# Multi-mixer residual network: gated convolution, local attention, long convolution, retention, FFN

A Trainium2 kernel in Tile, and a series of changes to it. Each change is traced through the code, then its result is given.

The residual stream stays in SBUF as eight [128, 272] tiles `x`, and each part projects a copy of it scaled by the norm's gains, multiplies the projections by the inverse root, mixes, and adds the result back in `residual`. Weights arrive as a stream of [128, 1024] chunks: `touch` loads them by DMA from the sync queue ahead of use, and ScalarE and VectorE split each into a high and a low F32R tile, so that `proj` sums three matmuls per k-tile in a PSUM `acc`. Norms square and sum on ScalarE and GpSimd, reduce over partitions with a matmul of ones, and form the inverse root from `Ln`, `Exp` and one Newton step. The local attention runs pairs of heads through score, softmax and output stages; the long convolution multiplies spectra made by DFT matmuls. Tiles of one tag share that tag's slots, and the waits between engines follow from which tiles each instruction reads and writes.

## The inputs

The reference program's inputs, by name, type and shape:

~~~text
x: float32 [1, 256, 1024]
norm_mix_g: float32 [4, 1024]
norm_ffn_g: float32 [4, 1024]
a_w_in: float32 [2, 1024, 3072]
a_conv_w: float32 [2, 3, 1024]
a_w_out: float32 [2, 1024, 1024]
b_w_qkv: float32 [1, 1024, 3072]
b_q_norm_g: float32 [1, 64]
b_k_norm_g: float32 [1, 64]
b_rpb: float32 [1, 16, 15, 31]
b_w_out: float32 [1, 1024, 1024]
c_w_in: float32 [1, 1024, 3072]
c_short_w: float32 [1, 3, 3072]
c_short_b: float32 [1, 3072]
c_f_w1: float32 [1, 33, 64]
c_f_b1: float32 [1, 64]
c_f_w2: float32 [1, 64, 64]
c_f_b2: float32 [1, 64]
c_f_w3: float32 [1, 64, 4096]
c_f_freq: float32 [1, 64]
c_f_skip: float32 [1, 2, 1024]
c_w_out: float32 [1, 1024, 1024]
f_w13: float32 [4, 1024, 5632]
f_w2: float32 [4, 2816, 1024]
meta_tokens_2: float32 [16, 1024]
norm_mix_w_2: float32 [1, 1024]
w_in_2: float32 [1, 1024, 5792]
ret_decay_fwd_2: float32 [1, 8]
ret_decay_bwd_2: float32 [1, 8]
ret_gn_w_2: float32 [1, 1024]
w_ret_out_2: float32 [1, 1024, 1024]
mla_q_norm_w_2: float32 [1, 384]
w_uq_2: float32 [1, 384, 768]
mla_kv_norm_w_2: float32 [1, 256]
w_uk_2: float32 [1, 256, 512]
w_uv_2: float32 [1, 256, 512]
w_mla_out_2: float32 [1, 512, 1024]
w_o_2: float32 [1, 1024, 1024]
norm_ffn_w_2: float32 [1, 1024]
w_ffn_gate_2: float32 [1, 1024, 2816]
w_ffn_up_2: float32 [1, 1024, 2816]
w_ffn_down_2: float32 [1, 2816, 1024]
norm_final_w_2: float32 [1024]
~~~

## The kernel

This version passes the check below. Parts that the changes do not touch are left out, as marked.

~~~python
import math
from contextlib import ExitStack
import numpy as np
import concourse.bass as bass
import concourse.tile as tile
from concourse import mybir
F32 = mybir.dt.float32
F32R = mybir.dt.float32r
AF = mybir.ActivationFunctionType
ALU = mybir.AluOpType
AX = mybir.AxisListType
PSUM = bass.MemoryType.PSUM
P = 128
T = 256
M = 16
TM = T + M
D = 1024
KD = D // P
FF = 2816
KF = FF // P
CH = 1024
EPS = 1e-6
GN_EPS = 1e-5
NEG = -1.0e30
R = np.arange
def stream_plan(parts):
    plan = []
    def add(name, mat, layer, cols, nk):
        plan.append((name, mat, layer, np.asarray(cols), nk))
    def ffn(i):
        for j in range(KF):
            add(f"g{i}_{j}", "f_w13", i, j * P + R(P), KD)
            add(f"u{i}_{j}", "f_w13", i, FF + j * P + R(P), KD)
        for m in range(KD):
            add(f"d{i}_{m}", "f_w2", i, m * P + R(P), KF)
    def outp(name, mat, layer, nk=KD):
        for m in range(KD):
            add(f"{name}_{m}", mat, layer, m * P + R(P), nk)
    def mixer_a(i, ia):
        for j in range(KD):
            for s, nm in ((1, "c"), (2, "u"), (0, "b")):
                add(f"a{i}{nm}_{j}", "a_w_in", ia, s * D + j * P + R(P), KD)
        outp(f"ao{i}", "a_w_out", ia)
    def mixer_b():
        for half in range(2):
            add(f"bv_{half}", "b_w_qkv", 0, 2 * D + half * 512 + R(512), KD)
            for j in range(half * 4, half * 4 + 4):
                add(f"bq_{j}", "b_w_qkv", 0, j * P + R(P), KD)
                add(f"bk_{j}", "b_w_qkv", 0, D + j * P + R(P), KD)
        outp("bo", "b_w_out", 0)
    def mixer_c():
        for j in range(KD):
            for s, nm in ((0, "v"), (1, "x1"), (2, "x2")):
                add(f"c{nm}_{j}", "c_w_in", 0, s * D + j * P + R(P), KD)
        outp("co", "c_w_out", 0)
# ... lines 56 to 102 left out
PARTS = ("a00", "f0", "b", "f1", "c", "f2", "a31", "f3", "s")
# ... lines 104 to 119 left out
VEC = {}
# ... lines 121 to 126 left out
NVEC = _n
def pack_vecs(inp):
    v = np.zeros((P, NVEC), np.float32)
    def put(name, a):
        v[:a.shape[0], VEC[name]:VEC[name] + a.shape[1]] = a
    def feat(a):
        return a.reshape(-1, P).T
# ... lines 134 to 145 left out
    put("bq", np.tile(inp["b_q_norm_g"].reshape(64, 1), (2, 1)))
    put("bk", np.tile(inp["b_k_norm_g"].reshape(64, 1), (2, 1)))
    put("df", np.tile(inp["ret_decay_fwd_2"].reshape(1, 8), (P, 1)))
    put("db", np.tile(inp["ret_decay_bwd_2"].reshape(1, 8), (P, 1)))
# ... lines 150 to 153 left out
CST = {"ident": 0, "ones": 128, "blk": 256, "center": 384, "perm": 512,
       "cosE": 0, "cosO": 128, "sinE": 256, "sinO": 384,
       "icE": 512, "isE": 640, "icO": 768, "isO": 896}
NCST = 640
NDFT = 1024
TAB = {"qcos": 0, "qsin": 256, "kcos": 512, "ksin": 784, "ctab": 1056, "krtab": 1312,
       "p1": 1584, "p2": 1984}
NTAB = 2384
# ... lines 162 to 180 left out
    def ang(pos, dim):
        half = dim // 2
        inv = (np.float32(10000.0) ** (-np.arange(half, dtype=np.float32) / np.float32(half)))
        a = pos.astype(np.float32)[:, None] * inv[None, :].astype(np.float32)
        return a.astype(np.float64).T
# ... lines 186 to 207 left out
def hyena_consts():
    seq = 256
    f = np.float32
    t = np.linspace(0.0, 1.0, seq).astype(f)[:, None]
    bands = np.linspace(1e-4, 15, 16).astype(f)
    ang = (f(2.0 * math.pi) * np.arange(seq, dtype=f)[:, None] / f(seq) * bands).astype(f)
    z = np.concatenate([t, np.cos(ang.astype(np.float64)), -np.sin(ang.astype(np.float64))], axis=-1)
    lt = math.log(1e-2)
    deltas = np.abs(np.linspace(lt / 1.5, lt / 0.3, D)).astype(f)
    dec = np.exp((-t * deltas).astype(np.float64))
    dec = dec.reshape(P, 2, D)
    return np.ascontiguousarray(z.T.astype(f)), np.ascontiguousarray(dec.astype(f))
def na_tables():
    t = np.arange(T)
    col, row = t // 4, t % 4
    start = np.clip(col - 8, 0, 48)
    kc = col[None, :]
    valid = (kc >= start[:, None]) & (kc < start[:, None] + 16)
    dr = row[None, :] - row[:, None] + 7
    dc = np.clip(col[None, :] - col[:, None] + 15, 0, 30)
    return valid, dr, dc
def pack_bias(rpb):
    valid, dr, dc = na_tables()
    pad = np.full((16, 15, 32), np.float32(NEG), np.float32)
    pad[:, :, :31] = rpb[0]
    dc = np.where(valid, dc, 31)
    full = pad[:, dr, dc]
    a, b = full[:, :128, 0:160], full[:, 128:, 96:256]
    return np.ascontiguousarray(np.stack([a, b], axis=2).reshape(16, P, 320))
class Body:
    def __init__(self, ctx, tc, a, plan, parts):
# ... lines 239 to 241 left out
        pool = lambda name, bufs, **k: ctx.enter_context(tc.tile_pool(name=name, bufs=bufs, **k))
# ... lines 243 to 246 left out
        self.np = pool("np", 2)
        self.pa = pool("pa", 4, space=PSUM)
        self.px = pool("px", 4, space=PSUM)
        self.pos = 0
        self.ei = 0
        self.loaded = 0
        self.split = 0
        self.nch = a["w"].shape[0]
        self.st, self.hi, self.lo = {}, {}, {}
    def _load(self, c):
        t = self.wst.tile([P, CH], F32, tag="wst", name=f"wst{c}")
        self.nc.sync.dma_start(t, self.a["w"][c])
        self.st[c] = t
    def _split(self, c):
        h = self.whi.tile([P, CH], F32R, tag="whi", name=f"whi{c}")
        l = self.wlo.tile([P, CH], F32R, tag="wlo", name=f"wlo{c}")
        s = self.st.pop(c)
        self.nc.scalar.copy(h, s)
        self.nc.vector.tensor_tensor(l, s, h.bitcast(F32), ALU.subtract)
        self.hi[c], self.lo[c] = h, l
    def touch(self, c):
        while self.loaded < min(self.nch, c + 4):
            self._load(self.loaded)
            self.loaded += 1
        while self.split < min(self.nch, c + 3):
            self._split(self.split)
            self.split += 1
    def weights(self, name, width=P):
        e = self.plan[self.ei]
        assert e[0] == name, (e[0], name)
        assert len(e[3]) == width
        self.ei += 1
        for k in range(e[4]):
            c, o = divmod(self.pos, CH)
            self.pos += width
            self.touch(c)
            yield k, self.hi[c][:, o:o + width], self.lo[c][:, o:o + width]
    def acc(self, n=T):
        t = self.pa.tile([P, 512], F32, tag="acc", name="acc")
        return t[:, :n]
    def aux(self, shape=None):
        t = self.px.tile([P, 512], F32, tag="aux", name="aux")
        return t
    def proj(self, name, xh, xl, n=T):
        acc = self.acc(n)
        nk = self.plan[self.ei][4]
        mm = self.nc.tensor.matmul
        for k, wh, wl in self.weights(name):
            mm(acc, wh, xh[k][:, :n], start=k == 0, stop=False)
            mm(acc, wh, xl[k][:, :n], start=False, stop=False)
            mm(acc, wl, xh[k][:, :n], start=False, stop=k == nk - 1)
        return acc
    def vec(self, name, i=0, n=1, p0=0, p1=P):
        o = VEC[name] + i
        return self.vecs[p0:p1, o:o + n]
    def cst(self, name, n=P):
        o = CST[name]
        src = self.dft if name[0] in "cis" and name not in ("center", "ident") else self.cs
        return src[:, o:o + n]
    def tab(self, name, n, p0=0, p1=P):
        o = TAB[name]
        return self.tb[p0:p1, o:o + n]
    def tmp(self, tag, shape=(P, TM), dt=F32, bufs=None):
        kw = {"bufs": bufs} if bufs else {}
        return self.tp.tile(list(shape), dt, tag=tag, name=tag, **kw)
    def ntmp(self, tag):
        return self.np.tile([P, TM], F32, tag=tag, name=tag)
    def setup(self):
        nc, a = self.nc, self.a
        self.vecs = self.cp.tile([P, NVEC], F32, tag="vecs", name="vecs")
        self.cs = self.cp.tile([P, NCST], F32, tag="cs", name="cs")
        self.x = []
        nc.sync.dma_start(self.vecs, a["vecs"])
        for k in range(KD):
            self.x.append(self.cp.tile([P, TM], F32, tag=f"x{k}", name=f"x{k}"))
        for k in range(KD):
            nc.sync.dma_start(self.x[k][:, :T], a["xt"][k * P:(k + 1) * P, :])
            nc.sync.dma_start(self.x[k][:, T:TM], a["mt"][k * P:(k + 1) * P, :])
        nc.sync.dma_start(self.cs, a["cs"])
        self.xh = [self.cp.tile([P, TM], F32R, tag=f"xh{k}", name=f"xh{k}") for k in range(KD)]
        self.xl = [self.cp.tile([P, TM], F32R, tag=f"xl{k}", name=f"xl{k}") for k in range(KD)]
        self.eps = self.cp.tile([P, 2], F32, tag="eps", name="eps")
        nc.gpsimd.memset(self.eps[:, 0:1], EPS)
        nc.gpsimd.memset(self.eps[:, 1:2], GN_EPS)
    def splitop(self, src, hi, lo, g=None, eng=None):
        nc = self.nc
        if g is None:
            nc.scalar.copy(hi, src)
            nc.vector.tensor_tensor(lo, src, hi.bitcast(F32), ALU.subtract)
        else:
            nc.scalar.activation(hi, src, AF.Copy, scale=g)
            nc.vector.scalar_tensor_tensor(lo, src, g, hi.bitcast(F32), ALU.mult, ALU.subtract)
    def begin_norm(self, gname, gi, n=T, perm=False, split=True):
        self.nrm = dict(g=gname, gi=gi, n=n, perm=perm, split=split)
        self.sq = None
    def feed_norm(self, k):
        nc, q = self.nc, self.nrm
        n = q["n"]
        src = self.x[k][:, :n]
        if q["perm"]:
            src = src.rearrange("p (r c) -> p c r", r=4)
            v = lambda t: t[:, :n].rearrange("p (c r) -> p c r", r=4)
        else:
            v = lambda t: t[:, :n]
        if q["split"]:
            self.splitop(src, v(self.xh[k]), v(self.xl[k]), self.vec(q["g"], q["gi"] * KD + k))
        s = self.ntmp("sq")
        nc.scalar.activation(v(s), src, AF.Square)
        if self.sq is None:
            self.sq = s
        else:
            t = self.ntmp("sqs")
            nc.gpsimd.tensor_tensor(t[:, :n], self.sq[:, :n], s[:, :n], ALU.add)
            self.sq = t
    def rsqrt(self, src, out, scale, eps, n, p1=P, preload=False):
        nc = self.nc
        t = self.ntmp("rs_t")[:p1, :n]
        y = self.ntmp("rs_y")[:p1, :n]
        b = self.ntmp("rs_b")[:p1, :n]
        nc.scalar.activation(t, src, AF.Identity, scale=scale, bias=self.eps[:p1, eps:eps + 1])
        if preload:
            nc.scalar.preload_act_table_set("natural_log_exp_and_others")
        nc.scalar.activation(b, t, AF.Ln)
        nc.scalar.activation(y, b, AF.Exp, scale=-0.5)
        nc.scalar.activation(b, y, AF.Square)
        nc.vector.tensor_tensor(b, b, t, ALU.mult)
        nc.vector.scalar_tensor_tensor(b, b, -3.0, y, ALU.add, ALU.mult)
        nc.scalar.activation(out, b, AF.Copy, scale=-0.5)
    def end_norm(self):
        n = self.nrm["n"]
        ss = self.aux()
        self.nc.tensor.matmul(ss[:, :n], self.cst("ones"), self.sq[:, :n], start=True, stop=True)
        rb = self.ntmp("rb")
        self.rsqrt(ss[:, :n], rb[:, :n], 1.0 / D, 0, n, preload=True)
        self.rb = rb
        return rb
    def residual(self, name, ops, nxt, perm=False):
        nc = self.nc
        oh, ol = ops
        if nxt:
            self.begin_norm(*nxt)
        for m in range(KD):
            acc = self.proj(f"{name}_{m}", oh, ol)
            x = self.x[m][:, :T]
            if perm:
                x = x.rearrange("p (r c) -> p r c", r=4)
                acc = acc.rearrange("p (c r) -> p r c", r=4)
            nc.vector.tensor_tensor(x, x, acc, ALU.add)
            if nxt:
                self.feed_norm(m)
        if nxt:
            self.end_norm()
    def op_tiles(self, n, width=T):
        oh = [self.tp.tile([P, width], F32R, tag=f"oh{k}", name=f"oh{k}", bufs=1) for k in range(n)]
        ol = [self.tp.tile([P, width], F32R, tag=f"ol{k}", name=f"ol{k}", bufs=1) for k in range(n)]
        return oh, ol
    def ffn(self, i, nxt):
        nc = self.nc
        oh, ol = self.op_tiles(KF)
        rb = self.rb[:, :T]
        for j in range(KF):
            ag = self.proj(f"g{i}_{j}", self.xh, self.xl)
            au = self.proj(f"u{i}_{j}", self.xh, self.xl)
            g = self.tmp("f_g")[:, :T]
            u = self.tmp("f_u")[:, :T]
            nc.vector.tensor_tensor(g, ag, rb, ALU.mult)
            nc.scalar.activation(g, g, AF.Silu)
            nc.vector.tensor_tensor(u, au, rb, ALU.mult)
            nc.vector.tensor_tensor(u, u, g, ALU.mult)
            self.splitop(u, oh[j], ol[j])
        self.residual(f"d{i}", (oh, ol), nxt)
    def conv3(self, out, src, w, b=None):
        nc = self.nc
        if b is None:
            nc.scalar.activation(out, src[:, 1:T + 1], AF.Copy, scale=w[1])
        else:
            nc.scalar.activation(out, src[:, 1:T + 1], AF.Identity, scale=w[1], bias=b)
        nc.vector.scalar_tensor_tensor(out, src[:, 0:T], w[0], out, ALU.mult, ALU.add)
        nc.vector.scalar_tensor_tensor(out, src[:, 2:T + 2], w[2], out, ALU.mult, ALU.add)
    def padded(self, tag):
        t = self.tmp(tag, (P, T + 2))
        self.nc.gpsimd.memset(t[:, 0:1], 0.0)
        self.nc.gpsimd.memset(t[:, T + 1:T + 2], 0.0)
        return t
    def mixer_a(self, i, ia, nxt):
        nc = self.nc
        oh, ol = self.op_tiles(KD)
        rb = self.rb[:, :T]
        rb2 = self.tmp("rb2")[:, :T]
        nc.gpsimd.tensor_tensor(rb2, rb, rb, ALU.mult)
        for j in range(KD):
            ac = self.proj(f"a{i}c_{j}", self.xh, self.xl)
            au = self.proj(f"a{i}u_{j}", self.xh, self.xl)
            ab = self.proj(f"a{i}b_{j}", self.xh, self.xl)
            cu = self.padded("a_cu")
            c = self.tmp("a_c")[:, :T]
            y = self.tmp("a_y")[:, :T]
            nc.vector.tensor_tensor(c, ac, rb2, ALU.mult)
            nc.vector.tensor_tensor(cu[:, 1:T + 1], c, au, ALU.mult)
            self.conv3(y, cu, [self.vec("aconv", (ia * 3 + s) * KD + j) for s in range(3)])
            b = self.tmp("a_b")[:, :T]
            nc.vector.tensor_tensor(b, ab, rb, ALU.mult)
            nc.vector.tensor_tensor(y, y, b, ALU.mult)
            self.splitop(y, oh[j], ol[j])
        self.residual(f"ao{i}", (oh, ol), nxt)
    def mixer_b(self, nxt):
        nc, mm = self.nc, self.nc.tensor.matmul
        oh, ol = self.op_tiles(KD)
        rb = self.rb[:, :T]
        rt = self.tmp("b_rt", (P, 2))
        for t in range(2):
            ps = self.aux()
            nc.tensor.transpose(ps[:, :P], rb[:, t * P:(t + 1) * P], self.cst("ident"))
            nc.scalar.copy(rt[:, t:t + 1], ps[:, 0:1])
        v = self.bpool.tile([P, 2, D], F32, tag="b_v", name="b_v", bufs=1)
        self.prest = [self.bpool.tile([P, 512], F32, tag=f"b_pr{i}", name=f"b_pr{i}", bufs=1) for i in range(2)]
        for t in self.prest:
            nc.gpsimd.memset(t, 0.0)
        qk, pp = {}, {}
        for j in range(KD + 2):
            if j < KD:
                if j % 4 == 0:
                    self.values(j // 4, v, rt)
                qk[j] = self.pair_qk(j, rb)
            if 0 <= j - 1 < KD:
                pp[j - 1] = self.pair_softmax(j - 1, *qk.pop(j - 1))
            if j - 2 >= 0:
                self.pair_out(j - 2, pp.pop(j - 2), v, oh[j - 2], ol[j - 2])
        self.residual("bo", (oh, ol), nxt, perm=True)
    def values(self, half, v, rt):
        nc, mm = self.nc, self.nc.tensor.matmul
        av = [self.pa.tile([P, 512], F32, tag="acc", name="acc") for _ in range(2)]
        for k, wh, wl in self.weights(f"bv_{half}", 512):
            for t in range(2):
                s = slice(t * P, (t + 1) * P)
                mm(av[t], self.xh[k][:, s], wh, start=k == 0, stop=False)
                mm(av[t], self.xh[k][:, s], wl, start=False, stop=False)
                mm(av[t], self.xl[k][:, s], wh, start=False, stop=k == KD - 1)
        for t in range(2):
            nc.scalar.activation(v[:, t, half * 512:(half + 1) * 512], av[t], AF.Copy, scale=rt[:, t:t + 1])
    def pair_qk(self, j, rb):
        nc, mm = self.nc, self.nc.tensor.matmul
        s = self.tmp("b_s", (P, 512))
        for i, nm in enumerate(("q", "k")):
            a = self.proj(f"b{nm}_{j}", self.xh, self.xl)
            nc.vector.tensor_tensor(s[:, i * T:(i + 1) * T], a, rb, ALU.mult)
        y = self.tmp("b_y", (P, 512))
        nc.scalar.activation(y, s, AF.Square)
        ss = self.aux()
        mm(ss, self.cst("blk"), y, start=True, stop=True)
        t = self.tmp("b_t", (P, 512))
        y = self.tmp("b_y", (P, 512))
        z = self.tmp("b_z", (P, 512))
        nc.vector.tensor_scalar(t, ss, 1.0 / 64, EPS, ALU.mult, ALU.add)
        nc.scalar.activation(z, t, AF.Ln)
        nc.scalar.activation(y, z, AF.Exp, scale=-0.5)
        nc.scalar.activation(z, y, AF.Square)
        nc.vector.tensor_tensor(z, z, t, ALU.mult)
        nc.vector.scalar_tensor_tensor(z, z, -3.0, y, ALU.add, ALU.mult)
        out = []
        for i, nm in enumerate(("q", "k")):
            c = slice(i * T, (i + 1) * T)
            o = self.tmp("b_" + nm, (P, T), bufs=3)
            nc.vector.scalar_tensor_tensor(o, s[:, c], self.vec("b" + nm), z[:, c], ALU.mult, ALU.mult)
            out.append(o)
        return out
    def pair_softmax(self, j, q, k):
        nc, mm = self.nc, self.nc.tensor.matmul
        pp = []
        for hh in range(2):
            h0 = hh * 64
            bias = self.bpool.tile([P, 320], F32, tag="b_bias", name="b_bias", bufs=3)
            nc.sync.dma_start(bias, self.a["bias"][2 * j + hh])
            ps = self.aux()
            for t in range(2):
                mm(ps[:, t * 160:(t + 1) * 160], q[h0:h0 + 64, t * P:(t + 1) * P],
                   k[h0:h0 + 64, t * 96:t * 96 + 160], start=True, stop=True)
            sc = self.bpool.tile([P, 2, 160], F32, tag="b_sc", name="b_sc", bufs=4)
            nc.vector.scalar_tensor_tensor(sc.rearrange("p t n -> p (t n)"), ps[:, :320], 0.125 / 4, bias,
                                           ALU.mult, ALU.add)
            st = self.bpool.tile([P, 8], F32, tag="b_st", name="b_st", bufs=4)
            nc.vector.tensor_reduce(st[:, 0:2], sc, AX.X, ALU.max, negate=True)
            for t in range(2):
                nc.scalar.activation(sc[:, t, :], sc[:, t, :], AF.Exp, bias=st[:, t:t + 1],
                                     accum_out=st[:, 2 + t:3 + t])
            nc.vector.reciprocal(st[:, 4:6], st[:, 2:4])
            for t in range(2):
                nc.vector.tensor_scalar(sc[:, t, :], sc[:, t, :], st[:, 4 + t:5 + t], None, ALU.mult)
            pp.append(sc)
        return pp
    def pair_out(self, j, pp, v, oh, ol):
        nc, mm = self.nc, self.nc.tensor.matmul
        big = self.aux()
        small = self.aux()
        for t in range(2):
            for hh in range(2):
                o = (t * 2 + hh) * P
                nc.tensor.transpose(big[:, o:o + P], pp[hh][:, t, 32 * t:32 * t + P], self.cst("ident"))
                r0 = 0 if t else P
                nc.tensor.transpose(small[:32, o:o + P], pp[hh][:, t, r0:r0 + 32], self.cst("ident"))
        pm = self.bpool.tile([P, 512], F32, tag="b_pm", name="b_pm", bufs=2)
        pr = self.prest[j % 2]
        nc.scalar.copy(pm, big)
        nc.scalar.copy(pr[0:32, 0:256], small[:32, 0:256])
        nc.scalar.copy(pr[96:128, 256:512], small[:32, 256:512])
        po = self.aux()
        for t in range(2):
            for hh in range(2):
                o = (t * 2 + hh) * P
                c0 = (2 * j + hh) * 64
                out = po[hh * 64:hh * 64 + 64, t * P:(t + 1) * P]
                mm(out, v[:, t, c0:c0 + 64], pm[:, o:o + P], start=True, stop=False)
                mm(out, v[:, 1 - t, c0:c0 + 64], pr[:, o:o + P], start=False, stop=True)
        self.splitop(po[:, :T], oh, ol)
    def sin(self, out, arg, n):
        nc = self.nc
        k = self.fp.tile([64, n], F32, tag="s_k", name="s_k")
        big = 12582912.0
        nc.vector.tensor_scalar(k, arg, float(1.0 / (2 * math.pi)), big, ALU.mult, ALU.add)
        nc.vector.tensor_scalar(k, k, big, None, ALU.subtract)
        c1 = 6.28125
        c2 = float(np.float32(0.0019340515136718750))
        c3 = float(2 * math.pi - c1 - c2)
        for c in (c1, c2, c3):
            nc.vector.scalar_tensor_tensor(arg, k, -c, arg, ALU.mult, ALU.add)
        pi = 3.1415925
        nc.vector.tensor_scalar(arg, arg, -pi, pi, ALU.max, ALU.min)
        nc.scalar.activation(out, arg, AF.Sin)
    def hyena_filters(self, hp, fp):
        nc, mm, a = self.nc, self.nc.tensor.matmul, self.a
        self.fp = fp
        self.dft = hp.tile([P, NDFT], F32, tag="dft", name="dft")
        nc.sync.dma_start(self.dft, a["dft"])
        zt = fp.tile([33, T], F32, tag="h_z", name="h_z", bufs=1)
        w1 = fp.tile([33, 64], F32, tag="h_w1", name="h_w1", bufs=1)
        w2 = fp.tile([64, 64], F32, tag="h_w2", name="h_w2", bufs=1)
        nc.sync.dma_start(zt, a["zt"])
        nc.sync.dma_start(w1, a["fw1"])
        nc.sync.dma_start(w2, a["fw2"])
        fr = self.vec("fr", p1=64)
        hid = None
        for w, b in ((w1, "b1"), (w2, "b2")):
            ps = self.aux()
            mm(ps[:64, :T], w, zt if hid is None else hid, start=True, stop=True)
            arg = fp.tile([64, T], F32, tag="h_arg", name="h_arg", bufs=2)
            nc.vector.tensor_scalar(arg, ps[:64, :T], self.vec(b, p1=64), fr, ALU.add, ALU.mult)
            hid = fp.tile([64, T], F32, tag="h_hid", name="h_hid", bufs=2)
            self.sin(hid, arg, T)
        self.H = {}
        CB = 256
        for n in range(2):
            hs = hp.tile([P, 2, D], F32, tag=f"hs{n}", name=f"hs{n}", bufs=1)
            hd = hp.tile([P, 2, D], F32, tag=f"hd{n}", name=f"hd{n}", bufs=1)
            self.H[n] = (hs, hd)
            for cb in range(D // CB):
                c = slice(cb * CB, (cb + 1) * CB)
                w3 = fp.tile([64, 2, CB], F32, tag="h_w3", name="h_w3")
                dec = fp.tile([P, 2, CB], F32, tag="h_dec", name="h_dec")
                nc.sync.dma_start(w3, a["fw3"][:, n, :, c])
                nc.sync.dma_start(dec, a["dec"][:, :, c])
                wsd = fp.tile([64, 2, CB], F32, tag="h_wsd", name="h_wsd")
                nc.vector.tensor_tensor(wsd[:, 0, :], w3[:, 0, :], w3[:, 1, :], ALU.add)
                nc.vector.tensor_tensor(wsd[:, 1, :], w3[:, 0, :], w3[:, 1, :], ALU.subtract)
                sd = []
                for par in range(2):
                    ps = self.aux()
                    mm(ps, hid[:, par::2], wsd.rearrange("p s c -> p (s c)"), start=True, stop=True)
                    f = fp.tile([P, 2, CB], F32, tag=f"h_f{par}", name=f"h_f{par}")
                    for s in range(2):
                        nc.vector.tensor_tensor(f[:, s, :], ps[:, s * CB:(s + 1) * CB], dec[:, par, :], ALU.mult)
                    if par == 0:
                        nc.gpsimd.memset(f[0:1, 1, :], 0.0)
                    sd.append(f)
                mx = []
                for par in range(2):
                    ab = fp.tile([P, 2, CB], F32, tag="h_ab", name="h_ab", bufs=2)
                    nc.scalar.activation(ab, sd[par], AF.Abs)
                    nc.vector.tensor_tensor(ab[:, 0, :], ab[:, 0, :], ab[:, 1, :], ALU.max)
                    mx.append(ab)
                nc.vector.tensor_tensor(mx[0][:, 0, :], mx[0][:, 0, :], mx[1][:, 0, :], ALU.add)
                ps = self.aux()
                mm(ps[:, :CB], self.cst("ones"), mx[0][:, 0, :], start=True, stop=True)
                inv = fp.tile([P, CB], F32, tag="h_inv", name="h_inv")
                nc.vector.reciprocal(inv, ps[:, :CB])
                pe, po = self.aux(), self.aux()
                for s, (ce, co) in enumerate((("cosE", "cosO"), ("sinE", "sinO"))):
                    mm(pe[:, s * CB:(s + 1) * CB], self.cst(ce), sd[0][:, s, :], start=True, stop=True)
                    mm(po[:, s * CB:(s + 1) * CB], self.cst(co), sd[1][:, s, :], start=True, stop=True)
                odd = fp.tile([P, 2, CB], F32, tag="h_odd", name="h_odd")
                nc.scalar.copy(odd.rearrange("p s c -> p (s c)"), po)
                pev = pe.rearrange("p (s c) -> p s c", s=2)
                nc.vector.tensor_tensor(hs[:, :, c], pev, odd, ALU.add)
                nc.vector.tensor_tensor(hd[:, :, c], pev, odd, ALU.subtract)
                for h in (hs, hd):
                    for s in range(2):
                        nc.vector.tensor_tensor(h[:, s, c], h[:, s, c], inv, ALU.mult)
    def long_conv(self, hp, us, n, g, gates, outs):
        nc, mm = self.nc, self.nc.tensor.matmul
        ps = self.aux()
        for i in range(2):
            for par in range(2):
                o = par * 256 + i * P
                nc.tensor.transpose(ps[:, o:o + P], us[i][:, par::2], self.cst("ident"))
        ut = hp.tile([P, 2, 256], F32, tag="l_ut", name="l_ut")
        nc.scalar.copy(ut.rearrange("p a c -> p (a c)"), ps)
        pe, po = self.aux(), self.aux()
        for s, (ce, co) in enumerate((("cosE", "cosO"), ("sinE", "sinO"))):
            mm(pe[:, s * 256:(s + 1) * 256], self.cst(ce), ut[:, 0, :], start=True, stop=True)
            mm(po[:, s * 256:(s + 1) * 256], self.cst(co), ut[:, 1, :], start=True, stop=True)
        odd = hp.tile([P, 512], F32, tag="l_odd", name="l_odd")
        nc.scalar.copy(odd, po)
        xs = hp.tile([P, 2, 2, 256], F32, tag="l_x", name="l_x", bufs=1)
        nc.vector.tensor_tensor(xs[:, 0].rearrange("p s c -> p (s c)"), pe, odd, ALU.add)
        nc.vector.tensor_tensor(xs[:, 1].rearrange("p s c -> p (s c)"), pe, odd, ALU.subtract)
        c = slice(g * 256, (g + 1) * 256)
        ys = hp.tile([P, 2, 2, 256], F32, tag="l_y", name="l_y", bufs=1)
        m = hp.tile([P, 2, 256], F32, tag="l_m", name="l_m")
# ... lines 664 to 670 left out
        yc = hp.tile([P, 2, 2, 256], F32, tag="l_yc", name="l_yc", bufs=1)
        nc.vector.tensor_tensor(yc[:, 0], ys[:, 0], ys[:, 1], ALU.add)
        nc.vector.tensor_tensor(yc[:, 1], ys[:, 0], ys[:, 1], ALU.subtract)
        for i in range(2):
            ps = self.aux()
            k = slice(i * P, (i + 1) * P)
            for par, (ic, is_) in enumerate((("icE", "isE"), ("icO", "isO"))):
                o = ps[:, par * P:(par + 1) * P]
                mm(o, yc[:, par, 0, k], self.cst(ic), start=True, stop=False)
                mm(o, yc[:, par, 1, k], self.cst(is_), start=False, stop=True)
            ch = 2 * g + i
            y = outs[i]
            nc.vector.scalar_tensor_tensor(
                y.rearrange("p (m a) -> p m a", a=2), us[i].rearrange("p (m a) -> p m a", a=2),
                self.vec("skip", n * KD + ch), ps[:, :T].rearrange("p (a m) -> p m a", a=2), ALU.mult, ALU.add)
            nc.vector.tensor_tensor(y, y, gates[i], ALU.mult)
    def mixer_c(self, hp, nxt):
        nc = self.nc
        oh, ol = self.op_tiles(KD)
        rb = self.rb[:, :T]
        for g in range(4):
            us, g1, g2 = [], [], []
            for j in (2 * g, 2 * g + 1):
                for s, (nm, lst) in enumerate((("v", us), ("x1", g1), ("x2", g2))):
                    a = self.proj(f"c{nm}_{j}", self.xh, self.xl)
                    t = self.padded("c_t")
                    nc.vector.tensor_tensor(t[:, 1:T + 1], a, rb, ALU.mult)
                    y = hp.tile([P, T], F32, tag=f"c_{nm}{j % 2}", name=f"c_{nm}{j % 2}")
                    self.conv3(y, t, [self.vec("cw", w * 24 + s * KD + j) for w in range(3)],
                               self.vec("cb", s * KD + j))
                    lst.append(y)
            z1 = [hp.tile([P, T], F32, tag=f"c_z{i}", name=f"c_z{i}") for i in range(2)]
            self.long_conv(hp, us, 0, g, g1, z1)
            z2 = [hp.tile([P, T], F32, tag=f"c_y{i}", name=f"c_y{i}") for i in range(2)]
            self.long_conv(hp, z1, 1, g, g2, z2)
            for i in range(2):
                self.splitop(z2[i], oh[2 * g + i], ol[2 * g + i])
        self.residual("co", (oh, ol), nxt)
    def gather_norm(self, sp, names, n, gname, tag):
        nc = self.nc
        cs, sq = [], None
        for i, nm in enumerate(names):
            a = self.proj(nm, self.xh, self.xl, n)
            c = sp.tile([P, TM], F32, tag="s_c", name="s_c", bufs=5)
            nc.vector.tensor_tensor(c[:, :n], a, self.rb[:, :n], ALU.mult)
            s = self.ntmp("sq")
            nc.scalar.activation(s[:, :n], c[:, :n], AF.Square)
            if sq is not None:
                t = self.ntmp("sqs")
                nc.gpsimd.tensor_tensor(t[:, :n], sq[:, :n], s[:, :n], ALU.add)
                s = t
            sq = s
            cs.append(c)
        ss = self.aux()
        nc.tensor.matmul(ss[:, :n], self.cst("ones"), sq[:, :n], start=True, stop=True)
        r = self.tmp("s_r")
        self.rsqrt(ss[:, :n], r[:, :n], 1.0 / (P * len(names)), 0, n)
        hi, lo = [], []
        for i, c in enumerate(cs):
            nc.vector.scalar_tensor_tensor(c[:, :n], c[:, :n], self.vec(gname, i), r[:, :n], ALU.mult, ALU.mult)
            h = sp.tile([P, TM], F32R, tag=f"{tag}h{i}", name=f"{tag}h{i}", bufs=1)
            l = sp.tile([P, TM], F32R, tag=f"{tag}l{i}", name=f"{tag}l{i}", bufs=1)
# ... lines 733 to 736 left out
    def rope_pair(self, sp, which, j, n):
# ... lines 738 to 743 left out
        o = sp.tile([P, TM], F32, tag=f"r_{which}", name=f"r_{which}", bufs=2)[:, :n]
# ... lines 745 to 749 left out
    def gate(self, name, out, silu):
        nc = self.nc
        a = self.proj(name, self.xh, self.xl)
        s = self.tmp("g_s")[:, :T]
        nc.vector.tensor_tensor(s, a, self.rb[:, :T], ALU.mult)
        nc.scalar.activation(out, s, AF.Tanh, scale=0.5)
        if silu is None:
            nc.vector.tensor_scalar(out, out, 0.5, 0.5, ALU.mult, ALU.add)
        else:
            nc.vector.tensor_scalar(s, s, 0.5, silu, ALU.mult, ALU.mult)
            nc.vector.scalar_tensor_tensor(out, out, 1.0, s, ALU.add, ALU.mult)
    def second(self, tp, nxt):
        nc = self.nc
        rh, rl = self.op_tiles(KD)
        gr = [tp.tile([P, T], F32, tag=f"gr{k}", name=f"gr{k}", bufs=1) for k in range(KD)]
        gm = [tp.tile([P, T], F32, tag=f"gm{k}", name=f"gm{k}", bufs=1) for k in range(KD)]
        mh = [tp.tile([P, T], F32R, tag=f"mh{k}", name=f"mh{k}", bufs=1) for k in range(4)]
        ml = [tp.tile([P, T], F32R, tag=f"ml{k}", name=f"ml{k}", bufs=1) for k in range(4)]
        with self.tc.tile_pool(name="sp", bufs=1) as sp:
            self.tp = sp
            self.heads(sp, rh, rl, gr, gm, mh, ml)
        with self.tc.tile_pool(name="mp", bufs=1) as mp:
# ... lines 772 to 781 left out
    def heads(self, sp, rh, rl, gr, gm, mh, ml):
        nc, mm = self.nc, self.nc.tensor.matmul
        rb = self.rb
        self.tb = sp.tile([P, NTAB], F32, tag="tab", name="tab", bufs=1)
        nc.sync.dma_start(self.tb, self.a["tab"])
        lg = sp.tile([P, 16], F32, tag="lg", name="lg", bufs=1)
# ... lines 788 to 794 left out
        t1 = sp.tile([P, TM], F32, tag="krope", name="krope")
# ... lines 796 to 802 left out
        v = sp.tile([P, 3, 512], F32, tag="s_v", name="s_v", bufs=1)
        for t in range(3):
            a = self.pa.tile([P, 512], F32, tag="acc", name="acc")
# ... lines 806 to 811 left out
        self.mrest = [sp.tile([P, T], F32, tag=f"m_ps{i}", name=f"m_ps{i}") for i in range(2)]
# ... lines 813 to 815 left out
        for h in range(8):
            j = h // 2
            if h % 2 == 0:
# ... lines 819 to 823 left out
                kt = [sp.tile([P, TM], F32, tag=f"kt{i}", name=f"kt{i}", bufs=2) for i in range(2)]
# ... lines 825 to 828 left out
            q = sp.tile([P, T], F32, tag="qe", name="qe", bufs=2)
# ... lines 830 to 836 left out
    def mla_head(self, sp, h, q, k, v, po):
# ... lines 838 to 840 left out
        for t in range(2):
            ps = self.aux()
            mm(ps[:, :TM], q[:, t * P:(t + 1) * P], k, start=True, stop=True)
            st = sp.tile([P, 4], F32, tag="m_st", name="m_st", bufs=4)
            p = sp.tile([P, TM], F32, tag="m_p", name="m_p", bufs=3)
# ... lines 846 to 858 left out
        pm = sp.tile([P, 512], F32, tag="m_pm", name="m_pm", bufs=2)
# ... lines 860 to 868 left out
    def ret_head(self, sp, h, rk, rq, lg, rh, rl):
        nc, mm = self.nc, self.nc.tensor.matmul
        g = sp.tile([P, 400], F32, tag="r_g", name="r_g", bufs=2)
# ... lines 872 to 881 left out
        v = sp.tile([P, 384], F32, tag="r_v", name="r_v", bufs=2)
# ... lines 883 to 890 left out
        sd = sp.tile([P, 3, T], F32, tag="r_sd", name="r_sd", bufs=2)
# ... lines 892 to 911 left out
    def final(self):
        nc = self.nc
        for k in range(KD):
            o = self.tmp("fin")[:, :T]
            nc.vector.scalar_tensor_tensor(o, self.x[k][:, :T], self.vec("nfin", k), self.rb[:, :T],
                                           ALU.mult, ALU.mult)
            nc.sync.dma_start(self.a["out"][k * P:(k + 1) * P, :], o)
    def dump(self):
        for k in range(KD):
            self.nc.sync.dma_start(self.a["out"][k * P:(k + 1) * P, :], self.x[k][:, :T])
    def norm_of(self, part):
        if part[0] == "f":
            i = int(part[1:])
            return ("nf2", 0) if i == 4 else ("nf", i)
        if part[0] == "a":
            return ("nm", int(part[1]))
        if part == "b":
            return ("nm", 1, T, True)
        if part == "c":
            return ("nm", 2)
        if part == "s":
            return ("nm2", 0, TM)
    def run(self):
# ... lines 935 to 945 left out
        for i, p in enumerate(order):
            last = i + 1 == len(order)
            nxt = self.norm_of(order[i + 1]) if not last else (("nfin", 0, T, False, False) if p == "f4" else None)
            with tc.tile_pool(name="tp", bufs=2) as tp:
# ... lines 950 to 957 left out
                elif p == "c":
                    with tc.tile_pool(name="hpool", bufs=1) as hp:
                        with tc.tile_pool(name="fpool", bufs=1) as fp:
# ... lines 961 to 964 left out
        with tc.tile_pool(name="tp", bufs=2) as tp:
# ... lines 966 to 990 left out
def build(tc, a, plan, parts=PARTS):
    with ExitStack() as ctx:
        Body(ctx, tc, a, plan, parts).run()
def kernel(**inputs):
# ... lines 995 to 999 left out
    aps = {k: nc.dram_tensor(k, v.shape, mybir.dt.from_np(v.dtype), kind="ExternalInput").ap()
           for k, v in arrays.items()}
    aps["out"] = nc.dram_tensor("out", (D, T), F32, kind="ExternalOutput").ap()
# ... lines 1003 to 1007 left out
~~~

## The check

Each version is built for the chip and then run in the instruction-level simulator with its race detector on. The run must end, and the outputs must be finite and agree with the reference within bounds. A version can fail by a data race (a PSUM bank conflict among them), a semaphore race, a deadlock, NaN or inf, wrong values, a read of memory that it has not written, or a refusal by the build. The simulator fills memory that was never written with NaN and refuses most reads of bytes that still belong to an earlier tile. Tile gives a tile its slot at its first write; tiles of one tag take their slots in the order in which the code first writes them, while other ready work may be reordered; a deadlock over slots is found when the kernel is built.

## Change 1, to the kernel above

~~~diff
--- before.py
+++ after.py
@@ -647,7 +647,7 @@
             for par in range(2):
                 o = par * 256 + i * P
                 nc.tensor.transpose(ps[:, o:o + P], us[i][:, par::2], self.cst("ident"))
-        ut = hp.tile([P, 2, 256], F32, tag="l_ut", name="l_ut")
+        ut = hp.tile([P, 2, 256], F32, tag="l_ut", name="l_ut", bufs=2)
         nc.scalar.copy(ut.rearrange("p a c -> p (a c)"), ps)
         pe, po = self.aux(), self.aux()
         for s, (ce, co) in enumerate((("cosE", "cosO"), ("sinE", "sinO"))):
~~~

The change gives the `l_ut` tag in `long_conv` two slots where it took the default of `hpool`. Two things are to be checked: whether each `ut` keeps its slot until the four matmuls into `pe` and `po` have read it, and whether `hpool` with the further `l_ut` slot fits in SBUF beside the other open pools.

`nc.scalar.copy(ut.rearrange("p a c -> p (a c)"), ps)` is the one writer of `ut`. The loop over `s` then makes two trips of two matmuls: `ut[:, 0, :]` goes into `pe` twice and `ut[:, 1, :]` into `po` twice. The slot is released only after all four. `mixer_c` runs four groups of two `long_conv` calls, eight `ut` tiles in code order, so with two slots the third copy waits for the first call's matmuls. Those need `dft`, their own `ut` and two `aux` tiles, never a later `ut`, so the wait ends and each `ut` is whole while it is read.

A `ut` is [128, 2, 256] in F32, 2 KiB per partition. The printed `hpool` tiles are 64 KiB with one such slot, of which `dft` and the four filter tiles are 36, and 66 KiB with two. With `fpool` at 23.5, `tp` at 18, `np` at 13 and the printed `x`, `xh`, `xl` and `cs` at 28, the sum is under 149 KiB of a partition of 224. The 4 KiB weight tiles, four slots each in `wst`, `whi` and `wlo`, add 48. The slot fits.

Verdict: it passes the check.

Result: the version passed the check.

## Change 2, to the kernel above

~~~diff
--- before.py
+++ after.py
@@ -462,56 +462,36 @@
         self.prest = [self.bpool.tile([P, 512], F32, tag=f"b_pr{i}", name=f"b_pr{i}", bufs=1) for i in range(2)]
         for t in self.prest:
             nc.gpsimd.memset(t, 0.0)
-        qk, pp = {}, {}
-        for j in range(KD + 2):
-            if j < KD:
-                if j % 4 == 0:
-                    self.values(j // 4, v, rt)
-                qk[j] = self.pair_qk(j, rb)
-            if 0 <= j - 1 < KD:
-                pp[j - 1] = self.pair_softmax(j - 1, *qk.pop(j - 1))
-            if j - 2 >= 0:
-                self.pair_out(j - 2, pp.pop(j - 2), v, oh[j - 2], ol[j - 2])
+        for half in range(2):
+            av = [self.pa.tile([P, 512], F32, tag="acc", name="acc") for _ in range(2)]
+            for k, wh, wl in self.weights(f"bv_{half}", 512):
+                for t in range(2):
+                    s = slice(t * P, (t + 1) * P)
+                    mm(av[t], self.xh[k][:, s], wh, start=k == 0, stop=False)
+                    mm(av[t], self.xh[k][:, s], wl, start=False, stop=False)
+                    mm(av[t], self.xl[k][:, s], wh, start=False, stop=k == KD - 1)
+            for t in range(2):
+                nc.scalar.activation(v[:, t, half * 512:(half + 1) * 512], av[t], AF.Copy, scale=rt[:, t:t + 1])
+            for j in range(half * 4, half * 4 + 4):
+                self.head_pair(j, rb, v, oh[j], ol[j])
         self.residual("bo", (oh, ol), nxt, perm=True)
-    def values(self, half, v, rt):
+    def head_pair(self, j, rb, v, oh, ol):
         nc, mm = self.nc, self.nc.tensor.matmul
-        av = [self.pa.tile([P, 512], F32, tag="acc", name="acc") for _ in range(2)]
-        for k, wh, wl in self.weights(f"bv_{half}", 512):
-            for t in range(2):
-                s = slice(t * P, (t + 1) * P)
-                mm(av[t], self.xh[k][:, s], wh, start=k == 0, stop=False)
-                mm(av[t], self.xh[k][:, s], wl, start=False, stop=False)
-                mm(av[t], self.xl[k][:, s], wh, start=False, stop=k == KD - 1)
-        for t in range(2):
-            nc.scalar.activation(v[:, t, half * 512:(half + 1) * 512], av[t], AF.Copy, scale=rt[:, t:t + 1])
-    def pair_qk(self, j, rb):
-        nc, mm = self.nc, self.nc.tensor.matmul
-        s = self.tmp("b_s", (P, 512))
-        for i, nm in enumerate(("q", "k")):
+        qk = []
+        for nm in ("q", "k"):
             a = self.proj(f"b{nm}_{j}", self.xh, self.xl)
-            nc.vector.tensor_tensor(s[:, i * T:(i + 1) * T], a, rb, ALU.mult)
-        y = self.tmp("b_y", (P, 512))
-        nc.scalar.activation(y, s, AF.Square)
-        ss = self.aux()
-        mm(ss, self.cst("blk"), y, start=True, stop=True)
-        t = self.tmp("b_t", (P, 512))
-        y = self.tmp("b_y", (P, 512))
-        z = self.tmp("b_z", (P, 512))
-        nc.vector.tensor_scalar(t, ss, 1.0 / 64, EPS, ALU.mult, ALU.add)
-        nc.scalar.activation(z, t, AF.Ln)
-        nc.scalar.activation(y, z, AF.Exp, scale=-0.5)
-        nc.scalar.activation(z, y, AF.Square)
-        nc.vector.tensor_tensor(z, z, t, ALU.mult)
-        nc.vector.scalar_tensor_tensor(z, z, -3.0, y, ALU.add, ALU.mult)
-        out = []
-        for i, nm in enumerate(("q", "k")):
-            c = slice(i * T, (i + 1) * T)
-            o = self.tmp("b_" + nm, (P, T), bufs=3)
-            nc.vector.scalar_tensor_tensor(o, s[:, c], self.vec("b" + nm), z[:, c], ALU.mult, ALU.mult)
-            out.append(o)
-        return out
-    def pair_softmax(self, j, q, k):
-        nc, mm = self.nc, self.nc.tensor.matmul
+            s = self.tmp("b_s" + nm)[:, :T]
+            q2 = self.tmp("b_q2")[:, :T]
+            nc.vector.tensor_tensor(s, a, rb, ALU.mult)
+            nc.scalar.activation(q2, s, AF.Square)
+            ss = self.aux()
+            mm(ss[:, :T], self.cst("blk"), q2, start=True, stop=True)
+            r = self.tmp("b_r")[:, :T]
+            self.rsqrt(ss[:, :T], r, 1.0 / 64, 0, T)
+            o = self.tmp("b_" + nm)[:, :T]
+            nc.vector.scalar_tensor_tensor(o, s, self.vec("b" + nm), r, ALU.mult, ALU.mult)
+            qk.append(o)
+        q, k = qk
         pp = []
         for hh in range(2):
             h0 = hh * 64
@@ -521,8 +501,8 @@
             for t in range(2):
                 mm(ps[:, t * 160:(t + 1) * 160], q[h0:h0 + 64, t * P:(t + 1) * P],
                    k[h0:h0 + 64, t * 96:t * 96 + 160], start=True, stop=True)
-            sc = self.bpool.tile([P, 2, 160], F32, tag="b_sc", name="b_sc", bufs=4)
-            nc.vector.scalar_tensor_tensor(sc.rearrange("p t n -> p (t n)"), ps[:, :320], 0.125 / 4, bias,
+            sc = self.bpool.tile([P, 2, 160], F32, tag="b_sc", name="b_sc", bufs=3)
+            nc.vector.scalar_tensor_tensor(sc.rearrange("p t n -> p (t n)"), ps[:, :320], 0.125, bias,
                                            ALU.mult, ALU.add)
             st = self.bpool.tile([P, 8], F32, tag="b_st", name="b_st", bufs=4)
             nc.vector.tensor_reduce(st[:, 0:2], sc, AX.X, ALU.max, negate=True)
@@ -533,9 +513,6 @@
             for t in range(2):
                 nc.vector.tensor_scalar(sc[:, t, :], sc[:, t, :], st[:, 4 + t:5 + t], None, ALU.mult)
             pp.append(sc)
-        return pp
-    def pair_out(self, j, pp, v, oh, ol):
-        nc, mm = self.nc, self.nc.tensor.matmul
         big = self.aux()
         small = self.aux()
         for t in range(2):
~~~

The change replaces the staggered `pair_qk`, `pair_softmax` and `pair_out` with one `head_pair` per pair, normalises through `rsqrt`, scales scores by `0.125`, and gives `b_sc` three slots. Two things are to be checked: whether `0.125` matches the factor that `q` and `k` carry out of `rsqrt`, and whether three `b_sc` slots hold every `sc` in `pp` until its transposes have read it.

`rsqrt` forms y = t^(-1/2) from `Ln` and `Exp`, squares it, multiplies by t, and `nc.vector.scalar_tensor_tensor(b, b, -3.0, y, ALU.add, ALU.mult)` leaves (y²t − 3)y, which is −2 times the inverse root. Its last line, `nc.scalar.activation(out, b, AF.Copy, scale=-0.5)`, removes the −2. The replaced `pair_qk` had no such line, so q and k each carried −2 and their product 4, which `0.125 / 4` undid. Now both carry factor 1, and `0.125`, one over the root of 64, is the right scale. `eps` index 0 selects `EPS`, the same constant.

Each `head_pair` writes two `sc` tiles and keeps both in its local `pp`. Every `sc` is read last by four transposes, two values of `t` into `big` and `small`, in that same call. The next pair's first `sc` takes the third slot; its second takes the slot of the earlier pair's first `sc`. The four transposes of that tile stand earlier in the code, read tiles written before them, and need slots only for `big` and `small`, two of the four `aux` slots. They run, the slot returns, and three suffice.

Verdict: it passes the check.

Result: the version passed the check.

## Change 3, on top of change 2

~~~diff
--- before.py
+++ after.py
@@ -265,7 +265,7 @@
         self.nc.vector.tensor_tensor(l, s, h.bitcast(F32), ALU.subtract)
         self.hi[c], self.lo[c] = h, l
     def touch(self, c):
-        while self.loaded < min(self.nch, c + 4):
+        while self.loaded < min(self.nch, c + 5):
             self._load(self.loaded)
             self.loaded += 1
         while self.split < min(self.nch, c + 3):
@@ -358,14 +358,12 @@
             t = self.ntmp("sqs")
             nc.gpsimd.tensor_tensor(t[:, :n], self.sq[:, :n], s[:, :n], ALU.add)
             self.sq = t
-    def rsqrt(self, src, out, scale, eps, n, p1=P, preload=False):
+    def rsqrt(self, src, out, scale, eps, n, p1=P):
         nc = self.nc
         t = self.ntmp("rs_t")[:p1, :n]
         y = self.ntmp("rs_y")[:p1, :n]
         b = self.ntmp("rs_b")[:p1, :n]
         nc.scalar.activation(t, src, AF.Identity, scale=scale, bias=self.eps[:p1, eps:eps + 1])
-        if preload:
-            nc.scalar.preload_act_table_set("natural_log_exp_and_others")
         nc.scalar.activation(b, t, AF.Ln)
         nc.scalar.activation(y, b, AF.Exp, scale=-0.5)
         nc.scalar.activation(b, y, AF.Square)
@@ -377,7 +375,7 @@
         ss = self.aux()
         self.nc.tensor.matmul(ss[:, :n], self.cst("ones"), self.sq[:, :n], start=True, stop=True)
         rb = self.ntmp("rb")
-        self.rsqrt(ss[:, :n], rb[:, :n], 1.0 / D, 0, n, preload=True)
+        self.rsqrt(ss[:, :n], rb[:, :n], 1.0 / D, 0, n)
         self.rb = rb
         return rb
     def residual(self, name, ops, nxt, perm=False):
@@ -565,9 +563,9 @@
         for w, b in ((w1, "b1"), (w2, "b2")):
             ps = self.aux()
             mm(ps[:64, :T], w, zt if hid is None else hid, start=True, stop=True)
-            arg = fp.tile([64, T], F32, tag="h_arg", name="h_arg", bufs=2)
+            arg = fp.tile([64, T], F32, tag="h_arg", name="h_arg")
             nc.vector.tensor_scalar(arg, ps[:64, :T], self.vec(b, p1=64), fr, ALU.add, ALU.mult)
-            hid = fp.tile([64, T], F32, tag="h_hid", name="h_hid", bufs=2)
+            hid = fp.tile([64, T], F32, tag="h_hid", name="h_hid")
             self.sin(hid, arg, T)
         self.H = {}
         CB = 256
@@ -596,7 +594,7 @@
                     sd.append(f)
                 mx = []
                 for par in range(2):
-                    ab = fp.tile([P, 2, CB], F32, tag="h_ab", name="h_ab", bufs=2)
+                    ab = fp.tile([P, 2, CB], F32, tag="h_ab", name="h_ab")
                     nc.scalar.activation(ab, sd[par], AF.Abs)
                     nc.vector.tensor_tensor(ab[:, 0, :], ab[:, 0, :], ab[:, 1, :], ALU.max)
                     mx.append(ab)
~~~

The change lets `touch` load one chunk further ahead, removes the `preload` option of `rsqrt`, and drops `bufs=2` from `h_arg`, `h_hid` and `h_ab`. Two things are to be checked: whether every `wst` load can get a slot from a chunk whose `_split` can run, and whether the `h_ab` slots suffice for both tiles that `mx` holds until they are added.

`touch(0)` now writes chunks 0 to 4 before the first `_split`. `_split(0)` reads only chunk 0 and writes one `whi` and one `wlo` tile; it needs nothing from chunk 4. A load that finds no free `wst` slot waits on the sync queue while ScalarE and VectorE split chunk 0, which frees one. A later call adds at most one load and one split, when `c` reaches a new chunk, and `whi` and `wlo` slots return from matmuls on earlier chunks. This place closes.

`fpool` has `bufs=1`, so `h_ab` now has one slot. In the loop over `par`, trip 0 writes `ab` and appends it to `mx`. Trip 1 must first write its own `ab` in `nc.scalar.activation(ab, sd[par], AF.Abs)` and needs that slot. The slot returns only after the last readers of `mx[0]`: the add of `mx[0][:, 0, :]` and `mx[1][:, 0, :]`, and the matmul with `self.cst("ones")` after it. The add reads `mx[1]`, the tile trip 1 cannot write. One slot, two tiles that must live together: the first waits for the second, the second for the first. The circle closes in the first filter block, at build.

Verdict: it deadlocks.

Result: the version deadlocked.

~~~text
DeadlockException: Deadlock detected!
Tile h_ab_7834 (needed by I-7835, InstActivation from kernel.py::598) is waiting for a slot of tag 'h_ab' (without tag= or offset=, a tile's tag is its name) of pool 'fpool' (bufs=1); all of that tag's slots are held by h_ab_7831.
Tile h_dec_7900 (needed by I-7902, InstDMACopy from kernel.py::581) is waiting for a slot of tag 'h_dec' (without tag= or offset=, a tile's tag is its name) of pool 'fpool' (bufs=1); all of that tag's slots are held by h_dec_7857.
Tile h_w3_7942 (needed by I-7944, InstDMACopy from kernel.py::580) is waiting for a slot of tag 'h_w3' (without tag= or offset=, a tile's tag is its name) of pool 'fpool' (bufs=1); all of that tag's slots are held by h_w3_7899.
[cut]
~~~

## Change 4, on top of change 2

~~~diff
--- before.py
+++ after.py
@@ -501,8 +501,8 @@
             for t in range(2):
                 mm(ps[:, t * 160:(t + 1) * 160], q[h0:h0 + 64, t * P:(t + 1) * P],
                    k[h0:h0 + 64, t * 96:t * 96 + 160], start=True, stop=True)
-            sc = self.bpool.tile([P, 2, 160], F32, tag="b_sc", name="b_sc", bufs=3)
-            nc.vector.scalar_tensor_tensor(sc.rearrange("p t n -> p (t n)"), ps[:, :320], 0.125, bias,
+            sc = self.bpool.tile([P, 2, 160], F32, tag="b_sc", name="b_sc", bufs=4)
+            nc.vector.scalar_tensor_tensor(sc.rearrange("p t n -> p (t n)"), ps[:, :320], 0.125 / 4, bias,
                                            ALU.mult, ALU.add)
             st = self.bpool.tile([P, 8], F32, tag="b_st", name="b_st", bufs=4)
             nc.vector.tensor_reduce(st[:, 0:2], sc, AX.X, ALU.max, negate=True)
~~~

The change gives `b_sc` four slots and multiplies the scores in `head_pair` by `0.125 / 4` where it multiplied by `0.125`. Two things are to be checked: whether `0.125 / 4` matches the factor that `q` and `k` carry out of `rsqrt`, and whether `bpool` with four `b_sc` slots fits in SBUF beside the other open pools.

In the version it starts from, `head_pair` normalises through `self.rsqrt(ss[:, :T], r, 1.0 / 64, 0, T)`. Inside it the Newton step leaves (y²t − 3)y, −2 times the inverse root, and `nc.scalar.activation(out, b, AF.Copy, scale=-0.5)` turns that into the inverse root itself. So `o` carries factor 1 for q and for k, and `ps` holds their plain product over 64 features. The attention scale for 64 features is 0.125. With `0.125 / 4` the product enters `sc` at 0.03125, a quarter of its weight, while `bias` is still added in full. Gains aside, normalised q and k have length 8, so the scaled product ranges to 8 and now only to 2. `Exp` then spreads each row far too evenly, and neither the maximum nor the row sum corrects that. The wrong weights pass through `po` and `residual` into `x`.

The fourth `sc` adds 1,280 bytes per partition. The kernel above also gives `b_sc` four slots in `bpool`, beside 22 KiB of `b_` tiles in `tp`; here those take 12.75 KiB. That fits, but the values are wrong.

Verdict: it gives wrong values.

Result: the version gave wrong values.

~~~text
output 0 (1, 256, 1024): relative error 3.918e-01 (under 2e-2 is asked for); farthest at (0, 177, 297): 0.7216818332672119 for -1.5644347667694092
~~~
